# Winograd-style gate phase: slots for the raw activation and weight blocks, load timing of the weight pairs, and draining of the RWKV post tasks

A Trainium2 kernel in Tile, reviewed for correctness before it was run.

## The reference

~~~python
import jax, jax.numpy as jnp
from jax import lax
import numpy as np
D_MODEL = 1024
BATCH = 1
SEQ = 1024
DEPTH = 2
BRANCH_W = D_MODEL // 2
N_BRANCHES = 3
POOL_WINDOWS = (2, 4, 8, 16)
POOL_GROUPS = 4
POOL_GROUP_W = BRANCH_W // POOL_GROUPS
RET_HEADS = 4
RET_HEAD_DIM = BRANCH_W // RET_HEADS
RET_CHUNK = 128
ROPE_BASE = 10000.0
RWKV_HEAD_DIM = 64
RWKV_HEADS = BRANCH_W // RWKV_HEAD_DIM
RWKV_W_LORA = 64
RWKV_A_LORA = 64
RWKV_SHIFT_W = 3 * BRANCH_W + RWKV_W_LORA + RWKV_A_LORA
IN_SPLIT_SIZES = (BRANCH_W, BRANCH_W, BRANCH_W, BRANCH_W, BRANCH_W, BRANCH_W,
                  RWKV_SHIFT_W, BRANCH_W, N_BRANCHES * D_MODEL)
D_IN = sum(IN_SPLIT_SIZES)
NORM_EPS = 1e-6
RET_NORM_EPS = 1e-5
RWKV_NORM_EPS = 64e-5
kernel_name = "hybrid_pool_retention_rwkv7_gated_parallel"
def rms_norm(x, g):
    x32 = x.astype(jnp.float32)
    y = x32 * lax.rsqrt(jnp.mean(x32 * x32, axis=-1, keepdims=True) + NORM_EPS)
    return (y * g).astype(x.dtype)
def head_norm(x, eps):
    x32 = x.astype(jnp.float32)
    mu = jnp.mean(x32, axis=-1, keepdims=True)
    xc = x32 - mu
    var = jnp.mean(xc * xc, axis=-1, keepdims=True)
    return xc * lax.rsqrt(var + eps)
def causal_pool_mixer(u, pool_w, pool_scale):
    B, T, _ = u.shape
    u32 = u.astype(jnp.float32)
    cs_pad = jnp.pad(jnp.cumsum(u32, axis=1), ((0, 0), (1, 0), (0, 0)))
    t_idx = jnp.arange(T)
    outs = []
    for gi, w in enumerate(POOL_WINDOWS):
        sl = slice(gi * POOL_GROUP_W, (gi + 1) * POOL_GROUP_W)
        c = cs_pad[..., sl]
        lower = jnp.pad(c[:, :T + 1 - w], ((0, 0), (w - 1, 0), (0, 0)))
        win_sum = c[:, 1:] - lower
        count = jnp.minimum(t_idx + 1, w).astype(jnp.float32)[None, :, None]
        outs.append(win_sum / count - u32[..., sl])
    d = jnp.stack(outs, axis=2).astype(u.dtype)
    y = jnp.einsum('btgc,gcd->btgd', d, pool_w).reshape(B, T, BRANCH_W)
    return y * pool_scale
def rotary(x, positions):
    half = x.shape[-1] // 2
    freqs = ROPE_BASE ** (-jnp.arange(half, dtype=jnp.float32) / half)
    ang = positions.astype(jnp.float32)[..., None] * freqs
    cos = jnp.cos(ang)[:, :, None, :]
    sin = jnp.sin(ang)[:, :, None, :]
    x32 = x.astype(jnp.float32)
    x1, x2 = x32[..., :half], x32[..., half:]
    return jnp.concatenate([x1 * cos - x2 * sin, x1 * sin + x2 * cos], axis=-1)
def retention(q, k, v, positions, ret_norm_g):
    dtype = q.dtype
    B, T, _ = q.shape
    H, dh, C = RET_HEADS, RET_HEAD_DIM, RET_CHUNK
    N = T // C
    qh = rotary(q.reshape(B, T, H, dh), positions)
    kh = rotary(k.reshape(B, T, H, dh), positions) * (dh ** -0.5)
    vh = v.reshape(B, T, H, dh).astype(jnp.float32)
    def to_chunks(a):
        return a.reshape(B, N, C, H, dh).transpose(0, 3, 1, 2, 4)
    qc, kc, vc = to_chunks(qh), to_chunks(kh), to_chunks(vh)
    log_gamma = jnp.log1p(-(2.0 ** (-5.0 - jnp.arange(H, dtype=jnp.float32))))
    i = jnp.arange(C, dtype=jnp.float32)
    diff = i[:, None] - i[None, :]
    decay_mask = jnp.where(diff >= 0,
                           jnp.exp(log_gamma[:, None, None] * jnp.maximum(diff, 0.0)),
                           0.0)
    scores = jnp.einsum('bhnid,bhnjd->bhnij', qc, kc) * decay_mask[None, :, None]
    o_intra = jnp.einsum('bhnij,bhnje->bhnie', scores, vc)
    k_tail = kc * jnp.exp(log_gamma[:, None] * (C - 1 - i))[None, :, None, :, None]
    kv = jnp.einsum('bhnjd,bhnje->bhnde', k_tail, vc)
    chunk_decay = jnp.exp(log_gamma * C)[None, :, None, None]
    def step(R, kv_n):
        return chunk_decay * R + kv_n, R
    _, R_prev = lax.scan(step, jnp.zeros((B, H, dh, dh), jnp.float32), jnp.moveaxis(kv, 2, 0))
    R_prev = jnp.moveaxis(R_prev, 0, 2)
    q_dec = qc * jnp.exp(log_gamma[:, None] * (i + 1.0))[None, :, None, :, None]
    o = o_intra + jnp.einsum('bhnid,bhnde->bhnie', q_dec, R_prev)
    o = o.transpose(0, 2, 3, 1, 4).reshape(B, T, H, dh)
    o = head_norm(o, RET_NORM_EPS).reshape(B, T, BRANCH_W) * ret_norm_g
    return o.astype(dtype)
def rwkv7_time_mix(p, shift_mu, w0, w2, a0, a2, k_k, k_a, r_k, ln_w, ln_b):
    dtype = p.dtype
    B, T, _ = p.shape
    H, N = RWKV_HEADS, RWKV_HEAD_DIM
    p_prev = jnp.pad(p[:, :-1], ((0, 0), (1, 0), (0, 0)))
    p = p + (p_prev - p) * shift_mu
    split_pts = (BRANCH_W, BRANCH_W + RWKV_W_LORA, 2 * BRANCH_W + RWKV_W_LORA,
                 3 * BRANCH_W + RWKV_W_LORA)
    r, wl, k, v, al = jnp.split(p, split_pts, axis=-1)
    w = -jax.nn.softplus(-(w0 + jnp.tanh(wl) @ w2)) - 0.5
    decay = jnp.exp(-jnp.exp(w.astype(jnp.float32)))
    a = jax.nn.sigmoid(a0 + al @ a2)
    def heads(z):
        return z.reshape(B, T, H, N).astype(jnp.float32)
    kk = heads(k * k_k)
    kk = kk / jnp.maximum(jnp.sqrt(jnp.sum(kk * kk, axis=-1, keepdims=True)), 1e-12)
    k = k * (1.0 + (a - 1.0) * k_a)
    r_h, k_h, v_h, a_h, w_h = heads(r), heads(k), heads(v), heads(a), heads(decay)
    xs = tuple(jnp.moveaxis(z, 1, 0) for z in (r_h, w_h, k_h, v_h, -kk, kk * a_h))
    def step(S, inp):
        r_t, w_t, k_t, v_t, a_t, b_t = inp
        sa = jnp.einsum('bhvk,bhk->bhv', S, a_t)
        S = (S * w_t[:, :, None, :] + sa[..., None] * b_t[:, :, None, :]
             + v_t[..., None] * k_t[:, :, None, :])
        return S, jnp.einsum('bhvk,bhk->bhv', S, r_t)
    _, y = lax.scan(step, jnp.zeros((B, H, N, N), jnp.float32), xs)
    y = jnp.moveaxis(y, 0, 1)
    y = head_norm(y, RWKV_NORM_EPS).reshape(B, T, BRANCH_W) * ln_w + ln_b
    bonus = jnp.sum(r_h * k_h * r_k, axis=-1, keepdims=True) * v_h
    y = y + bonus.reshape(B, T, BRANCH_W)
    return y.astype(dtype)
def hybrid_layer(x, c_act, positions, norm_g, w_ada, b_ada, w_in, pool_w, pool_scale,
                 ret_norm_g, shift_mu, w0, w2, a0, a2, k_k, k_a, r_k, ln_w, ln_b,
                 w_branch, w_out):
    B, T, D = x.shape
    mod = c_act @ w_ada + b_ada
    shift, scale, gate = jnp.split(mod[:, None, :], 3, axis=-1)
    h = rms_norm(x, norm_g) * (1.0 + scale) + shift
    proj = h @ w_in
    points = np.cumsum(IN_SPLIT_SIZES)[:-1].tolist()
    pool_u, pool_g, q, k, v, ret_g, rw, rw_g, gate_logits = jnp.split(proj, points, axis=-1)
    o_pool = causal_pool_mixer(pool_u, pool_w, pool_scale) * jax.nn.silu(pool_g)
    o_ret = retention(q, k, v, positions, ret_norm_g) * jax.nn.silu(ret_g)
    o_rwkv = rwkv7_time_mix(rw, shift_mu, w0, w2, a0, a2, k_k, k_a, r_k,
                            ln_w, ln_b) * jax.nn.silu(rw_g)
    branches = jnp.stack([o_pool, o_ret, o_rwkv], axis=2)
    y = jnp.einsum('btnw,nwd->btnd', branches, w_branch)
    gates = jax.nn.sigmoid(gate_logits.reshape(B, T, N_BRANCHES, D))
    merged = jnp.sum(gates * y, axis=2)
    return x + gate * (merged @ w_out)
def setup_inputs(seed: int = 0) -> dict:
    key = jax.random.key(seed)
    ks = jax.random.split(key, 24)
    L, D, W = DEPTH, D_MODEL, BRANCH_W
    nrm = jax.random.normal
    f32 = jnp.float32
    return {
        "x": nrm(ks[0], (BATCH, SEQ, D), f32),
        "c": nrm(ks[1], (BATCH, D), f32),
        "positions": jnp.broadcast_to(jnp.arange(SEQ, dtype=jnp.int32), (BATCH, SEQ)),
        "norm_g": 1.0 + 0.05 * nrm(ks[2], (L, D), f32),
        "w_ada": 0.5 * D ** -0.5 * nrm(ks[3], (L, D, 3 * D), f32),
        "b_ada": 0.01 * nrm(ks[4], (L, 3 * D), f32),
        "w_in": D ** -0.5 * nrm(ks[5], (L, D, D_IN), f32),
        "pool_w": POOL_GROUP_W ** -0.5 * nrm(ks[6], (L, POOL_GROUPS, POOL_GROUP_W, POOL_GROUP_W), f32),
        "pool_scale": 1.0 + 0.1 * nrm(ks[7], (L, W), f32),
        "ret_norm_g": 1.0 + 0.05 * nrm(ks[8], (L, W), f32),
        "rwkv_shift_mu": jax.random.uniform(ks[9], (L, RWKV_SHIFT_W), f32),
        "rwkv_w0": jax.random.uniform(ks[10], (L, W), f32, -6.0, 1.0),
        "rwkv_w2": 0.5 * RWKV_W_LORA ** -0.5 * nrm(ks[11], (L, RWKV_W_LORA, W), f32),
        "rwkv_a0": 0.1 * nrm(ks[12], (L, W), f32),
        "rwkv_a2": 0.5 * RWKV_A_LORA ** -0.5 * nrm(ks[13], (L, RWKV_A_LORA, W), f32),
        "rwkv_k_k": 0.85 + 0.05 * nrm(ks[14], (L, W), f32),
        "rwkv_k_a": 1.0 + 0.05 * nrm(ks[15], (L, W), f32),
        "rwkv_r_k": 0.1 * nrm(ks[16], (L, RWKV_HEADS, RWKV_HEAD_DIM), f32),
        "rwkv_ln_w": 1.0 + 0.05 * nrm(ks[17], (L, W), f32),
        "rwkv_ln_b": 0.01 * nrm(ks[18], (L, W), f32),
        "w_branch": W ** -0.5 * nrm(ks[19], (L, N_BRANCHES, W, D), f32),
        "w_out": D ** -0.5 * nrm(ks[20], (L, D, D), f32),
        "final_g": 1.0 + 0.05 * nrm(ks[21], (D,), f32),
    }
def reference(x, c, positions, norm_g, w_ada, b_ada, w_in, pool_w, pool_scale, ret_norm_g,
              rwkv_shift_mu, rwkv_w0, rwkv_w2, rwkv_a0, rwkv_a2, rwkv_k_k, rwkv_k_a,
              rwkv_r_k, rwkv_ln_w, rwkv_ln_b, w_branch, w_out, final_g):
    c_act = jax.nn.silu(c)
    for l in range(DEPTH):
        x = hybrid_layer(x, c_act, positions, norm_g[l], w_ada[l], b_ada[l], w_in[l],
                         pool_w[l], pool_scale[l], ret_norm_g[l], rwkv_shift_mu[l],
                         rwkv_w0[l], rwkv_w2[l], rwkv_a0[l], rwkv_a2[l], rwkv_k_k[l],
                         rwkv_k_a[l], rwkv_r_k[l], rwkv_ln_w[l], rwkv_ln_b[l],
                         w_branch[l], w_out[l])
    return rms_norm(x, final_g)
_drawn_inputs = setup_inputs
def setup_inputs(seed=0):
    import zlib
    import numpy as np
    out = dict(_drawn_inputs(seed))
    spreads = {}
    factors = {'b_ada': 4.673,
     'pool_scale': 3.8,
     'ret_norm_g': 7.291,
     'rwkv_w2': 7.6,
     'rwkv_a0': 8.0,
     'rwkv_k_k': 4.199,
     'rwkv_k_a': 4.306,
     'rwkv_ln_w': 6.786,
     'rwkv_ln_b': 46.861}
    for name, (base, spread) in spreads.items():
        noise = np.random.default_rng([zlib.crc32(name.encode()), seed]).standard_normal(out[name].shape)
        drawn = base * np.exp(spread * noise) if base else spread * noise
        out[name] = __import__('jax').numpy.asarray(drawn.astype(out[name].dtype))
    for name, factor in factors.items():
        out[name] = (out[name] * factor).astype(out[name].dtype)
    return out
~~~

## The kernel before

This version deadlocked:

~~~text
DeadlockException: Deadlock detected!
Tile gs_1687_9188 (needed by I-9189, InstDMACopy from kernel.py::1494) is waiting for a slot of tag 'rk' of pool 'tp' (bufs=4); all of that tag's slots are held by gs_1600_8841, gs_1601_8843, gs_1649_9004, gs_1650_9006.
Tile gs_1713_9288 (needed by I-9289, InstDMACopy from kernel.py::1494) is waiting for a slot of tag 'vp' of pool 'tp' (bufs=2); all of that tag's slots are held by gs_1651_9008, gs_1652_9010.
Tile wh_1280_7427 (needed by I-7431, InstTensorCopy from kernel.py::482) is waiting for a slot of tag 'wh' of pool 'wp' (bufs=3); all of that tag's slots are held by wh_1255_7298, wh_1258_7304, wh_1277_7421.
Tile S_2522_13801 (needed by I-13803, InstMemset from kernel.py::902) is waiting for a slot of tag 'S' of pool 'sp' (bufs=2); all of that tag's slots are held by S_2230_12088, S_2231_12089.
Tile wraw_1359_7764 (needed by I-7765, InstDMACopy from kernel.py::1384) is waiting for a slot of tag 'mi' of pool 'tp' (bufs=8); all of that tag's slots are held by wraw_1292_7509, wraw_1293_7511, wraw_1294_7513, wraw_1295_7515, wraw_1318_7581, wraw_1319_7583, wraw_1320_7585, wraw_1321_7587.
Tile wr_1604_8847 (needed by I-8848, InstDMACopy from kernel.py::465) is waiting for a slot of tag 'wr' of pool 'wp' (bufs=3); all of that tag's slots are held by wr_1282_7429, wr_1583_8793, wr_1586_8799.
If the tiles on a line above must be live at the same time, raise bufs= for their tag or give some of them another tag.
[cut]
~~~

Parts that the change does not touch are left out, as marked.

~~~python
import math
from collections import deque
from contextlib import ExitStack
import concourse.bass as bass
import concourse.tile as tile
from concourse import mybir
from concourse._compat import with_exitstack
F32 = mybir.dt.float32
F32R = mybir.dt.float32r
I32 = mybir.dt.int32
AF = mybir.ActivationFunctionType
ALU = mybir.AluOpType
PSUM = bass.MemoryType.PSUM
DRAM = bass.MemoryType.DRAM
P = 128
D = 1024
T = 1024
L = 2
W = 512
HF = 512
NKT = D // P
WINDOWS = (2, 4, 8, 16)
RH = 4
CH = 64
KAPPA = math.exp(-0.5)
NORM_EPS = 1e-6
RET_EPS = 1e-5
RWKV_EPS = 64e-5
VEC = {}
# ... lines 30 to 37 left out
NVEC = _n
CST = {}
# ... lines 40 to 46 left out
NCST = _n
# ... lines 48 to 57 left out
ITEMS = [("lora",)]
# ... lines 59 to 63 left out
ADA = []
_n = 0
SHIFT, SCALE = {}, {}
# ... lines 67 to 75 left out
FIRST = [("lora",), ("k", 0), ("r", 0)]
EARLY = (4, 6, 8, 10, 12)
@with_exitstack
def trunk_kernel(ctx, tc, xT, cvec, pos, vecs, consts, w_ada, w_all, pool_w, lora_w, out):
    nc = tc.nc
    cp = ctx.enter_context(tc.tile_pool(name="cp", bufs=1))
    hp_ = ctx.enter_context(tc.tile_pool(name="hb", bufs=32))
    wp = ctx.enter_context(tc.tile_pool(name="wp", bufs=2))
    gp = ctx.enter_context(tc.tile_pool(name="gp", bufs=1))
    rp = ctx.enter_context(tc.tile_pool(name="rp", bufs=4))
    tp = ctx.enter_context(tc.tile_pool(name="tp", bufs=4))
    sp = ctx.enter_context(tc.tile_pool(name="sp", bufs=2))
    ps_a = ctx.enter_context(tc.tile_pool(name="psa", bufs=3, space=PSUM))
    ps_m = ctx.enter_context(tc.tile_pool(name="psm", bufs=2, space=PSUM))
    ps_c = ctx.enter_context(tc.tile_pool(name="psc", bufs=1, space=PSUM))
    dp = ctx.enter_context(tc.tile_pool(name="dp", bufs=1, space=DRAM))
    uid = [0]
    def gtile(s):
        return gp.tile([P, 32 * P + 8], F32, tag="G", name=nm(s))
# ... lines 95 to 98 left out
    def slot(tag, n, w=HF):
        def f(s, dt=F32):
            return tp.tile([P, w], dt, tag=tag, name=nm(s), bufs=n)
        return f
    t_rk = slot("rk", 4)
    t_lt = slot("lt", 4)
    t_ri = slot("ri", 14)
    t_mi = slot("mi", 8, HF + 16)
    t_mo = slot("mo", 4, HF + 16)
    t_vp = slot("vp", 2)
    t_cs = slot("cs", 3)
    mi = lambda s: t_mi(s)[:, 0:HF]
    mo = lambda s: t_mo(s)[:, 0:HF]
    def mx(s):
        t = ps_m.tile([P, HF], F32, tag="mx", name=nm(s))
# ... lines 114 to 117 left out
    two = ps_c.tile([P, 2 * HF], F32, tag="two", name="two")
# ... lines 119 to 122 left out
    def hb(s):
        return hp_.tile([P, HF], F32R, tag="hb", name=nm(s))
    def r8(s):
        return rp.tile([P, 2048], F32, tag="r8", name=nm(s))
    cact = cp.tile([P, 8], F32, name="cact")
    nc.sync.dma_start(out=cact, in_=cvec)
    o = CST["bone"]
    cst = cp.tile([P, o], F32, name="cst")
    bone = cp.tile([P, P], F32R, name="bone")
# ... lines 132 to 136 left out
    for l in range(L):
        v = cp.tile([P, NVEC], F32, name=f"vec{l}")
        vec.append(v)
    fixed = cp.tile([P, 4], F32, name="fixed")
# ... lines 141 to 144 left out
    xst = cp.tile([P, P], F32, name="xst")
    nc.gpsimd.memset(xst, 0.0)
    mod = [cp.tile([P, 24], F32, name=f"mod{l}") for l in range(L)]
    acoef = [cp.tile([P, 8], F32, name=f"acoef{l}") for l in range(L)]
    omu = [cp.tile([P, 13], F32, name=f"omu{l}") for l in range(L)]
    oka = [cp.tile([P, 4], F32, name=f"oka{l}") for l in range(L)]
# ... lines 151 to 169 left out
    def cond_act():
        cth = sp.tile([P, 8], F32, tag="mn", name=nm("cth"))
# ... lines 172 to 180 left out
    def ada(l, g, slot_, gap=2200, acc_=t_lt, ws=None):
        n = len(ADA[g][1])
        W_ = n * P
# ... lines 184 to 223 left out
    rope_d = dp.tile([3, P, HF], F32, name="rope_d")
    def rope_tables():
        yield 15000
        MAGIC = 12582912.0
        TWO_PI = 2.0 * math.pi
# ... lines 229 to 234 left out
        PI_F = 3.1415925
        for h in range(2):
            s = slice(h * HF, (h + 1) * HF)
            pi = t_mi("posi", I32)[:, 0:HF]
            tc.keep_in_program_order(nc.sync.dma_start(out=pi, in_=pos[:, s].to_broadcast([P, HF])))
            ang = mi("ang")
            nc.vector.tensor_copy(ang, pi)
            nc.vector.tensor_scalar_mul(ang, ang, cs("freq"))
            n = mi("nrot")
            for big in (4096.0, 1.0):
                nc.vector.tensor_scalar(n, ang, 1.0 / (TWO_PI * big), MAGIC, op0=ALU.mult, op1=ALU.add)
# ... lines 246 to 248 left out
                yield 6000
            m = mi("over")
            nc.vector.tensor_scalar_add(n, ang, math.pi / 2)
            nc.vector.tensor_scalar(m, n, math.pi, -TWO_PI, op0=ALU.is_gt, op1=ALU.mult)
# ... lines 253 to 261 left out
    xd = [dp.tile([8, 2, P, HF], F32, name=f"xd{l}") for l in range(1)]
    gd = dp.tile([3, 8, 2, P, HF], F32, name="gd")
    hd = [dp.tile([8, 2, P, HF], F32, name=f"hd{l}") for l in range(L)]
    od = [dp.tile([3, 4, 2, P, HF], F32, name=f"od{l}") for l in range(L)]
    names = ("norm", "post", "rwkv", "mix", "ada")
    lanes = {k: deque() for k in names}
    due = {k: 0.0 for k in names}
    clock = [0.0]
    ET = mybir.EngineType
# ... lines 271 to 319 left out
    def advance(k):
# ... lines 321 to 324 left out
        try:
            dt = next(q[0])
        except StopIteration:
            q.popleft()
# ... lines 329 to 345 left out
    def side(*gens):
        q = [[clock[0], g] for g in gens]
        while q:
# ... lines 349 to 353 left out
            try:
                dt = next(e[1])
            except StopIteration:
                q.remove(e)
                continue
            e[0] = max(e[0], clock[0]) + (dt or 0.0)
    def pump():
        for k in names:
            while lanes[k] and due[k] <= clock[0] and advance(k):
                pass
    def drain(*ks):
        while any(lanes[k] for k in ks):
            for k in ks:
# ... lines 367 to 430 left out
    planner = plan()
    assert [next(planner)[1] for _ in range(3)] == FIRST
    wready = deque()
    def wprep(big=False):
# ... lines 435 to 456 left out
        for j in range(2):
# ... lines 458 to 460 left out
            else:
                hi = wp.tile([P, HF], F32R, tag="wh", name=nm("wh"), bufs=3)
                lo = wp.tile([P, HF], F32R, tag="wl", name=nm("wl"), bufs=3)
            raw = wp.tile([P, HF], F32, tag="wr", name=nm("wr"), bufs=3)
# ... lines 465 to 478 left out
    def acc_ps():
        return ps_a.tile([P, HF], F32, tag="acc", name=nm("acc"))
# ... lines 481 to 493 left out
    def rstd_task(accs, res, late=True):
# ... lines 495 to 502 left out
        rn = sp.tile([P, 4], F32, tag="rn", name=nm("rn"))[:, 0:n]
# ... lines 504 to 561 left out
    def pool_task(l, g, u, sg):
        pw = [sp.tile([P, P], F32R, tag=f"pw{j}", name=nm("pw"), bufs=1) for j in range(2)]
# ... lines 564 to 567 left out
        XW = HF + 16
        for h in range(2):
            ux = u[h]
            cur, step = ux, 1
            while step < w:
                nxt = t_mo("pt")
                lo = 2 * step - 1
                nc.gpsimd.tensor_tensor(
                    nxt[:, lo:XW], cur[:, lo:XW], cur[:, lo - step : XW - step], op=ALU.add
                )
                cur = nxt
                step *= 2
            yield 1000 + 1900 * int(math.log2(w))
# ... lines 581 to 603 left out
    def layer_norm(y, n, w, eps, tile_, eng=nc.vector):
        y3 = y.rearrange("p (n w) -> p n w", w=w)
        mean = sp.tile([P, n], F32, tag="mn", name=nm("mn"))
        nc.vector.tensor_reduce(mean, y3, axis=mybir.AxisListType.X, op=ALU.add)
        nc.vector.tensor_scalar_mul(mean, mean, 1.0 / w)
        yc = tile_("yc")
        yc3 = yc.rearrange("p (n w) -> p n w", w=w)
        eng.tensor_tensor(
            yc3, y3, mean.unsqueeze(2).to_broadcast([P, n, w]), op=ALU.subtract
        )
        sq = tile_("ysq")
        nc.scalar.square(sq, yc)
        var = sp.tile([P, n], F32, tag="vr", name=nm("vr"))
# ... lines 617 to 622 left out
    def ret_task(l, hd, qT, kT, vT, sg):
# ... lines 624 to 629 left out
        for h in range(2):
# ... lines 631 to 656 left out
            R = []
            for c in range(4):
                R.append(prev)
                nx = sp.tile([P, P], F32, tag="R", name=nm("R"), bufs=4)
# ... lines 661 to 691 left out
    def rwkv_task(l, hp, kT, rT, vp, lt, lw):
        hc = slice(hp * P, (hp + 1) * P)
        AR = r8("AR").rearrange("p (c j t) -> p c j t", j=2, t=CH)
        BK = r8("BK").rearrange("p (c j t) -> p c j t", j=2, t=CH)
        Gf = gtile("G")
        G = Gf[:, 0 : 32 * P].rearrange("p (u n) -> p u n", n=P)
# ... lines 698 to 700 left out
        Z = r8("Z").rearrange("p (c n) -> p c n", n=P)
        pc = sp.tile([P, 16], F32, tag="pc", name=nm("pc"))
# ... lines 703 to 707 left out
        def prepare(h):
# ... lines 709 to 711 left out
            lora_mm(pss, lw, hc, lt[h])
            sg = t_ri("sg")
            nc.scalar.activation(sg, pss[0], AF.Tanh, bias=vv(l, "w0", hp), scale=0.5)
            yield 400
            aT = t_ri("aT")
            nc.scalar.activation(aT, pss[1], AF.Tanh, bias=vv(l, "a0", hp), scale=0.5)
            sq = t_ri("ksq")
            nc.scalar.activation(sq, kT[h], AF.Square, scale=vv(l, "k_k", hp))
            sqh = t_ri("ksh", F32R)
            nc.scalar.copy(sqh, sq)
            sql = t_ri("ksl", F32R)
            nc.vector.tensor_tensor(sql, sq, sqh.bitcast(F32), op=ALU.subtract)
            Lc = t_ri("Lc")
            for c in range(8):
                if c % 2 == 0:
# ... lines 727 to 769 left out
            nc.vector.scalar_tensor_tensor(rk, rT[h], vv(l, "r_k", hp), aT, op0=ALU.mult, op1=ALU.mult)
            rkh = t_ri("rkh", F32R)
            nc.scalar.copy(rkh, rk)
            rkl = t_ri("rkl", F32R)
            nc.gpsimd.tensor_tensor(rkl, rk, rkh.bitcast(F32), op=ALU.subtract)
            yield wait(vp[h])
# ... lines 776 to 784 left out
        def bonus(h):
# ... lines 786 to 788 left out
            mmul(ps, bone, rks[h][1], start=False, stop=True)
            bv = t_ri("bv")
            nc.vector.scalar_tensor_tensor(bv, ps, 0.5, vp[h], op0=ALU.mult, op1=ALU.mult)
            bvs.append(bv)
# ... lines 793 to 820 left out
        MT = r8("MT")
        M, T1, Lo = two[0:64, :], MT[0:64, 0:1024], MT[0:64, 1024:2048]
        AV = MT[64:128, :]
# ... lines 824 to 830 left out
        def invert():
# ... lines 832 to 840 left out
            M3, L3 = (x.rearrange("p (t s) -> p t s", s=32) for x in (M, Lo))
            tm = t_ri("tm")[0:64, :]
            for i in range(1, 31):
                n = 31 - i
# ... lines 845 to 899 left out
        SS = [sp.tile([P, P], F32, tag="S", name=nm("S"), bufs=2) for _ in range(2)]
# ... lines 901 to 904 left out
        for c in range(16):
            par = c % 2
            prog[(l, hp)] = c
            if c % 8 == 0:
                y = t_ri("y")
            S, Sn = SS[par], SS[1 - par]
            pcc = pc[:, c : c + 1]
            SP = sp.tile([P, P], F32, tag="SP", name=nm("SP"), bufs=1)
# ... lines 913 to 917 left out
            if c > 1:
                tc.add_manual_dep(
# ... lines 920 to 926 left out
            ch = ps_c.tile([P, HF], F32, tag="ch", name=nm("ch"))
# ... lines 928 to 953 left out
            if c % 8 == 7:
                h = c // 8
                yn = layer_norm(y, 8, 64, RWKV_EPS, t_ri, nc.gpsimd)
                posts[l, hp, h] = add("post", rwkv_post(l, hp, h, yn, bvs[h]))
    def rwkv_post(l, hp, h, yn, bv):
        yield 6500
        yield wait(yn, spare=3000)
        ps = mx("yt")
        for j in range(4):
            trans(ps[:, j * P : (j + 1) * P], yn[:, j * P : (j + 1) * P])
        ob = t_ri("wob")
        nc.vector.scalar_tensor_tensor(ob, ps, vv(l, "ln_w", hp), bv, op0=ALU.mult, op1=ALU.add)
        nc.sync.dma_start(out=od[l][2, hp, h], in_=ob)
        yield 100
    def shift_evac(l, mui, ps, h, am_prev, dst):
# ... lines 969 to 971 left out
        if h == 0:
            nc.gpsimd.memset(dst[:, 0:1], 0.0)
            carry = sp.tile([P, 1], F32, tag="carry", name=nm("carry"), bufs=6)
# ... lines 975 to 983 left out
    def rotary(ps, h, dst):
        for i in (h, 2):
            if rope[i] is None:
                rope[i] = t_cs("cs")
                nc.sync.dma_start(out=rope[i], in_=rope_d[i])
        sin = rope[2][64 * h : 64 * h + 64, :]
# ... lines 990 to 995 left out
    L_ = None
    def enter_layer(l):
        nonlocal L_
        rope[:] = [None, None, None]
        L_ = (l, {}, {}, [])
        L_[3].extend(lora_load(l))
    def lora_load(l):
        raw = wp.tile([P, W], F32, tag="wr", name=nm("lraw"), bufs=3)
        nc.sync.dma_start(out=raw, in_=lora_w[l])
        lw = [cp.tile([P, W], F32R, tag=f"lw{j}", name=nm("lw")) for j in range(2)]
# ... lines 1006 to 1010 left out
    def evac(item, ps, h):
# ... lines 1012 to 1020 left out
        elif kind in ("k", "r", "v"):
            i = item[1]
            mui = {"k": 0, "r": 4, "v": 8}[kind] + i
            if kind == "v":
                d = t_vp("vp")
            else:
                d = t_rk(kind)
            st.setdefault(item, [None, None])[h] = d
            ams[item] = shift_evac(l, mui, ps, h, ams.get(item), d)
# ... lines 1030 to 1032 left out
        elif kind == "wg":
            i = item[1]
            finish("rwkv", st[("task", i)])
            finish("post", posts[l, i, h])
            o = mo("ol")
            nc.sync.dma_start(out=o, in_=od[l][2, i, h])
# ... lines 1039 to 1056 left out
        elif kind in ("pg", "rg"):
            s = mi("silu")
            silu2(s, ps)
            st.setdefault(item, [None, None])[h] = s
# ... lines 1061 to 1066 left out
        elif kind in ("rq", "rk"):
            d = mi(kind)
            st.setdefault(item, [None, None])[h] = d
            rotary(ps, h, d)
        elif kind == "rv":
            d = mi("rv")
            st.setdefault(item, [None, None])[h] = d
            nc.scalar.copy(d, ps)
# ... lines 1075 to 1087 left out
    def xdma(h, *kts):
        for kt in kts:
            xt = (mi if h == 0 else t_ri if kt < 7 else t_rk)("x")
            nc.sync.dma_start(out=xt, in_=xT[kt, h])
            xin[h].append(xt)
# ... lines 1093 to 1109 left out
    def rstd(h):
        rn = sp.tile([P, 4], F32, tag="rn", name=nm("rn"))
# ... lines 1112 to 1118 left out
    def rstd_copy(h):
        rbs[h] = t_vp("rbs")
        nc.scalar.copy(rbs[h], rbc[h])
    def normed(h, *kts, eng=None):
# ... lines 1123 to 1134 left out
        h_cur[h].append((hi, lo))
    def low(eng, h, kt):
        hi, lo = h_cur[h][kt]
        eng.tensor_tensor(lo, xin[h][kt], hi.bitcast(F32), op=ALU.subtract)
    wraw = {}
    def wdma(j, *tiles):
        for i in tiles:
            if j == 0:
                wbig.append(r8("wbig"))
            wraw[j, i] = wp.tile([P, HF], F32, tag="wr", name=nm("wr"), bufs=3)
            nc.sync.dma_start(out=wraw[j, i], in_=w_all[0, i, j])
    def wsp(j, *tiles):
        for i in tiles:
            o = j * D
            hi, lo = wbig[i][:, o : o + HF].bitcast(F32R), wbig[i][:, o + HF : o + D].bitcast(F32R)
            split(wraw[j, i], hi, lo)
            wparts[i].append((hi, lo))
    def mms(h, kt, *tiles):
        r = h_cur[h][kt]
        for b, js in ((0, (0, 1)), (1, (0,))):
            for i in tiles or range(3):
                for j in js:
                    w = wparts[i][kt // 4][j][:, kt % 4 * P : kt % 4 * P + P]
                    mmul(acc6[h][i], w, r[b], start=kt == 0 and b == 0 and j == 0, stop=kt == 7 and b == 1)
    def steps(g, n):
        for _ in range(n):
            next(g)
    with tc.manual_schedule(engines={ET.PE, ET.DVE, ET.Activation, ET.Pool}):
        V, G_ = nc.vector, nc.gpsimd
        aw = [[] for _ in range(6)]
        gs = [ada(0, g, None, ws=aw[g]) for g in range(6)]
        def aload(g, n):
            ada_load(0, g, wada_slot, aw[g], n)
        def both(kt, eng=None):
            for h in range(2):
                affine(h, kt)
                low(eng or G_, h, kt)
        def astep(g, nxt=None):
            for _ in range(8):
                steps(gs[g], 1)
                if nxt is not None:
                    aload(nxt, 1)
        cond_act()
        xdma(0, *range(8))
        nc.sync.dma_start(out=cst, in_=consts[:, 0 : CST["bone"]])
        nc.sync.dma_start(out=vec[0], in_=vecs[0])
        xdma(1, *range(8))
        wdma(0, 0)
        aload(0, 4)
        wdma(0, 1, 2)
        aload(1, 4)
        for g, n in ((2, 4), (3, 2)):
            for _ in range(n):
                w = wp.tile([P, HF], F32, tag=("wh", "wl")[_ % 2], name=nm("wada"), bufs=3)
                ada_load(0, g, lambda _: w, aw[g], 1)
        sq(0, *range(8))
        sums(0)
        sq(1, 0, 1, 2)
        rstd(0)
        rstd_bc(0)
        derive(0)
        sq(1, 3, 4, 5, 6)
        rstd_copy(0)
        normed(0, 2, 3, eng=G_)
        normed(0, 0)
        sq(1, 7)
        sums(1)
        wsp(0, 0)
        normed(0, 4, eng=G_)
        normed(0, 1)
        steps(gs[0], 6)
        rstd(1)
        steps(gs[0], 3)
        aload(3, 2)
        rstd_bc(1)
        wsp(0, 1, 2)
        steps(gs[1], 2)
        affine(0, 0)
        steps(gs[1], 1)
        normed(1, 0)
        low(V, 0, 0)
        affine(1, 0)
        steps(gs[1], 2)
        normed(1, 1)
        low(V, 1, 0)
        steps(gs[1], 3)
        rstd_copy(1)
        acc6[0] = [acc_ps() for _ in range(3)]
        mms(0, 0)
        normed(1, 2, 3)
        acc6[1] = [ps_c.tile([P, HF], F32, tag="ch", name=nm("acc")), cyt(), cyt()]
        mms(1, 0, 0, 1)
        steps(gs[1], 1)
        mms(1, 0, 2)
        normed(0, 5, 6, eng=G_)
        both(1)
        wdma(1, 0, 1, 2)
        aload(4, 6)
        steps(gs[2], 8)
        mms(0, 1)
        mms(1, 1, 0, 1)
        steps(gs[2], 1)
        mms(1, 1, 2)
        wsp(1, 0)
        normed(0, 7, eng=G_)
        both(2)
        steps(gs[3], 8)
        aload(4, 2)
        mms(0, 2)
        mms(1, 2, 0, 1)
        steps(gs[3], 1)
        mms(1, 2, 2)
        wsp(1, 1)
        both(3)
        wsp(1, 2)
        normed(1, 4, eng=G_)
        astep(4, 5)
        mms(0, 3)
        mms(1, 3, 0, 1)
        steps(gs[4], 1)
        mms(1, 3, 2)
        both(4)
        normed(1, 5, eng=G_)
        both(5)
        astep(5)
        mms(0, 4)
        mms(1, 4)
        normed(1, 6, 7, eng=V)
        mms(0, 5)
        mms(1, 5, 0, 1)
        steps(gs[5], 1)
        mms(1, 5, 2)
        both(6, V)
        both(7, V)
        wprep(True)
        wprep()
        mms(0, 6)
        mms(0, 7)
        mms(1, 6)
        mms(1, 7)
    seen[0] = len(nc.cur_bb.bb.instructions)
    for h in range(2):
        for kt in range(8):
            nc.sync.dma_start(out=hd[0][kt, h], in_=xin[h][kt])
    L_ = (0, {}, {}, [])
    L_[3].extend(lora_load(0))
    for i in range(3):
        evac(FIRST[i], acc6[0][i], 0)
    for i in range(3):
        evac(FIRST[i], acc6[1][i], 1)
    wprep()
    setup_rest()
    add("mix", rope_tables())
    late_ada = [(0, g) for g in (6, 7)] + [(1, g) for g in range(8)]
    for l in range(L):
        if l:
            enter_layer(l)
        hs = h_cur
        def in_tile(ws, h):
            ps = acc_ps()
            for j in range(2):
                mm3(ps, ws[j], hs[h][4 * j : 4 * j + 4], j == 0, j == 1)
            return ps
        def in_tile2(ws):
            pss = [acc_ps(), acc_ps()]
            for j in range(2):
                for h in range(2):
                    mm3(pss[h], ws[j], hs[h][4 * j : 4 * j + 4], j == 0, j == 1)
            return pss
        if l:
            first = [wready.popleft() for _ in range(3)]
            assert [it for it, _ in first] == FIRST
            for h in range(2):
                finish("norm", ntask[h])
                for it, ws in first:
                    if h == 1 and it == first[0][0]:
                        wprep()
                    evac(it, in_tile(ws, h), h)
        while wready[0][0] != ("merge",):
            it, ws = wready.popleft()
            if ws is None:
                clock[0] = max(clock[0], min((due[k] for k in names if lanes[k]), default=0.0))
                pump()
                wprep()
                continue
            wprep()
            for h, ps in enumerate(in_tile2(ws)):
                evac(it, ps, h)
        wready.popleft()
        drain("rwkv", "mix")
        gate_ada = []
        add("ada", iter([6000]))
        while late_ada:
            task = add("ada", ada(*late_ada.pop(0), t_lt))
            if len(gate_ada) < 2:
                gate_ada.append(task)
        TT = [[] for _ in range(4)]
        raws = []
        def load_h(kt, tile_):
            for k, h in ((kt, 0), (kt, 1), (kt + 4, 0), (kt + 4, 1)):
                x = tile_("traw")
                nc.sync.dma_start(out=x, in_=hd[l][k, h])
                raws.append(x)
        def form(f, room):
            sub = lambda o, x, y: nc.vector.tensor_tensor(o, x, y, op=ALU.subtract)
            for kt in range(4):
                b11, b12, b21, b22 = raws[4 * kt : 4 * kt + 4]
                if f == 0:
                    sub(b11, b12, b11)
                elif f == 1:
                    sub(b12, b22, b12)
                    sub(b22, b22, b11)
                elif f == 3:
                    sub(b21, b21, b22)
                x = (b11, b22, b12, b21)[f]
                hi, lo = room(kt)
                split(x, hi, lo, nc.vector if kt % 2 else nc.gpsimd)
                TT[f].append((hi, lo))
                yield 1300
        for kt in range(4):
            load_h(kt, mi if kt < 2 else t_ri)
        def roomy(n):
            t = []
            def room(kt):
                if n == 2:
                    if kt == 0:
                        t.append(gtile("T"))
                    o = 2 * kt * HF
                elif n < 2:
                    if kt % 2 == 0:
                        t.append(r8("T"))
                    o = kt % 2 * D
                else:
                    return hb("thi"), hb("tlo")
                return t[-1][:, o : o + HF].bitcast(F32R), t[-1][:, o + HF : o + D].bitcast(F32R)
            return room
        tasks = [add("norm", form(f, roomy(f))) for f in range(3)]
        while wready[0][0][0] != "forms":
            it, ws = wready.popleft()
            wprep()
            for h, ps in enumerate(in_tile2(ws)):
                evac(it, ps, h)
        pairs = wready.popleft()[0][1]
        tasks.append(add("norm", form(3, roomy(3))))
        def loads(p):
            a, b = p
            r = []
            for it, j in ((a, 0), (b, 0), (b, 1), (a, 1)):
                r.append(mi("wraw"))
                nc.sync.dma_start(out=r[-1], in_=w_all[l, ITEMS.index(it), j])
            return r
        def wsplit(x):
            hi = wp.tile([P, HF], F32R, tag="wh", name=nm("wh"), bufs=3)
            lo = wp.tile([P, HF], F32R, tag="wl", name=nm("wl"), bufs=3)
            split(x, hi, lo)
            return hi, lo
        def wforms():
            def comb(x, y, op):
                t = t_ri("wsum")
                nc.vector.tensor_tensor(t, x, y, op=op)
                return t
            nxt = loads(pairs[0])
            for i in range(len(pairs)):
                a11, a21, a22, a12 = nxt
                yield wsplit(a11)
                s1 = comb(a21, a22, ALU.add)
                yield wsplit(s1)
                s2 = comb(s1, a11, ALU.subtract)
                yield wsplit(s2)
                if i + 1 < len(pairs):
                    nxt = loads(pairs[i + 1])
                yield wsplit(a12)
                yield wsplit(comb(a11, a21, ALU.subtract))
                yield wsplit(comb(a12, s2, ALU.subtract))
                yield wsplit(a22)
        ready_w = deque()
        source = wforms()
        def prod(ps, b, first):
            while len(ready_w) < 3:
                w = next(source, None)
                if w is None:
                    break
                ready_w.append(w)
            if len(ready_w) == 1:
                wprep()
            w = ready_w.popleft()
            settle()
            if not first:
                clock[0] = max(clock[0], ready.get(ps.tensor.name, 0.0))
            for k in range(4):
                ks = slice(k * P, (k + 1) * P)
                for j, (x, y) in enumerate(((w[0], b[k][0]), (w[0], b[k][1]), (w[1], b[k][0]))):
                    mmul(ps, x[:, ks], y, start=first and k + j == 0, stop=k == 3 and j == 2, skip_group_check=True)
                    pump()
        b11, b21, b22 = hs[0][0:4], hs[0][4:8], hs[1][4:8]
        t_cc = t_ri
        for p, (ia, ib) in enumerate(pairs):
            last = p + 1 == len(pairs)
            ca = acc_ps()
            prod(ca, b11, True)
            cd, cb = acc_ps(), acc_ps()
            nc.scalar.copy(cb, ca)
            for f in range(1 if p == 0 else 0):
                finish("norm", tasks[0])
            prod(cd, TT[0], True)
            s5 = t_cc("s5")
            nc.scalar.copy(s5, cd)
            if p == 0:
                finish("norm", tasks[1])
            prod(cb, TT[1], False)
            s2 = t_cc("s2")
            nc.scalar.copy(s2, cb)
            prod(ca, b21, False)
            evac(ia, ca, 0)
            if p == 0:
                finish("norm", tasks[2])
            prod(cb, TT[2], False)
            nc.vector.tensor_tensor(s5, cb, s5, op=ALU.add)
            evac(ib, s5, 1)
            prod(cd, b22, False)
            nc.vector.tensor_tensor(s2, cd, s2, op=ALU.add)
            evac(ia, s2, 1)
            if p == 0:
                finish("norm", tasks[3])
            prod(cb, TT[3], False)
            evac(ib, cb, 0)
        merged = None
        gates = {}
        def slots_o(n, h):
            if (n, h) in ((0, 0), (1, 1)):
                return [t_ri("oz") for _ in range(8)]
            if (n, h) in ((0, 1), (2, 0)):
                return [mi("oy") for _ in range(8)]
            G = gtile("oG")
            return [G[:, i * HF : (i + 1) * HF] for i in range(8)]
        def load_o(n, h):
            at_ = slots_o(n, h)
            for kt in range(4):
                o = mo("ol")
                nc.sync.dma_start(out=o, in_=od[l][n, kt, h])
                hi, lo = (x.bitcast(F32R) for x in at_[2 * kt : 2 * kt + 2])
                split(o, hi, lo)
                osplit[n][h].append((hi, lo))
                yield 1250
        gs_free = [t_ri] * 6 + [t_rk] * 4 + [t_vp] * 2 + [t_cs] * 2
        gs_used = {}
        def gate_tile(key):
            gs_used[key] = gs_free.pop(0)
            gates[key] = gs_used[key]("gs")
            return gates[key]
        brs = deque((n, d) for n in range(3) for d in (0, 2, 4, 6))
        def prefetch():
            for j in range(min(2, len(brs))):
                n, d0 = brs[j]
                for d in (d0, d0 + 1):
                    if (n, d, 0) not in gates:
                        if j and len(gs_free) < 7:
                            return
                        for h in range(2):
                            nc.sync.dma_start(out=gate_tile((n, d, h)), in_=gd[n, d, h])
        osplit = [[[], []] for _ in range(3)]
        unsplit = deque()
        otask = {}
        def next_o(n, h):
            if n < 3:
                otask[n, h] = add("norm", load_o(n, h))
        for nh in ((0, 0), (0, 1), (1, 0)):
            next_o(*nh)
        mt = [r8("mrg") for _ in range(4)]
        merged = [[None, None] for _ in range(8)]
        while wready[0][0][0] != "out":
            it, ws = wready.popleft()
            prefetch()
            wprep()
            if it[0] == "wg":
                for h, ps in enumerate(in_tile2(ws)):
                    evac(it, ps, h)
            elif it[0] == "gate":
                n, d = it[1], it[2]
                gleft[l] -= 1
                for h, ps in enumerate(in_tile2(ws)):
                    nc.scalar.activation(gate_tile((n, d, h)), ps, AF.Tanh, scale=0.5)
            else:
                n, d0 = it[1], it[2]
                assert brs.popleft() == (n, d0)
                if (n, d0) == (1, 4):
                    next_o(2, 0)
                for d, h in [(d, h) for h in range(2) for d in (d0, d0 + 1)]:
                    finish("norm", otask[n, h])
                    if d0 == 6 and (d, h) == (d0, 1):
                        next_o(n + 1, 1)
                    ps = acc_ps()
                    mm3(ps, ws[d - d0], osplit[n][h], True, True)
                    o = (d % 2) * T + h * HF
                    m = mt[d // 2][:, o : o + HF]
                    s = gates.pop((n, d, h))
                    if n == 0:
                        nc.vector.scalar_tensor_tensor(m, s, 1.0, ps, op0=ALU.add, op1=ALU.mult)
                    else:
                        nc.vector.scalar_tensor_tensor(s, s, 1.0, ps, op0=ALU.add, op1=ALU.mult)
                        (nc.vector if n == 2 else nc.gpsimd).tensor_tensor(m, m, s, op=ALU.add)
                    gs_free.append(gs_used.pop((n, d, h)))
                    merged[d][h] = m
                    if n == 2:
                        unsplit.append((d, h))
                    while unsplit and gleft[l] == 0:
                        d_, h_ = unsplit.popleft()
                        a, b = hb("mhi"), hb("mlo")
                        split(merged[d_][h_], a, b, nc.vector)
                        merged[d_][h_] = (a, b)
        if l:
            drain("ada")
        for task in gate_ada:
            finish("ada", task)
        h_next = [[], []]
        ntask = [None, None]
        if l + 1 < L:
            parts = [(0, slice(0, HF)), (1, slice(0, HF))]
        else:
            parts = [(0, slice(0, HF)), (1, slice(0, HF // 2)), (1, slice(HF // 2, HF))]
        for part, (h, sl) in enumerate(parts):
            if sl.start == 0:
                xs = [None] * 8
                acc = t_rk("ssum")
            for i, d in enumerate(out_order(l, part)):
                it, ws = wready.popleft()
                assert it == ("out", d, part)
                last = (i, h) == (7, 1)
                while last and len(wready) < 3 and l + 1 < L:
                    wprep(big=True)
                if not last:
                    wprep()
                    if kept(l) and part:
                        while len(wready) < 2 and wready[-1][0][:2] != ("out", 7):
                            wprep()
                if sl.start == 0:
                    xr = (mi if h == 0 else t_ri if d < 7 else t_rk)("xres")
                    src = xT if l == 0 else xd[0]
                    nc.sync.dma_start(out=xr, in_=src[d, h])
                    xs[d] = xr
                xr = xs[d][:, sl]
                ps = acc_ps()[:, 0 : xr.free_size()]
                for j in range(2):
                    rhs = [[m[:, sl] for m in merged[k][h]] for k in range(4 * j, 4 * j + 4)]
                    mm3(ps, ws[j], rhs, j == 0, j == 1)
                nc.vector.scalar_tensor_tensor(
                    xr, ps, mod[l][:, 16 + d : 17 + d], xr, op0=ALU.mult, op1=ALU.add
                )
                if l + 1 < L:
                    nc.sync.dma_start(out=xd[0][d, h], in_=xr)
                if d == 7:
                    sq = mo("sq")[:, sl]
                    nc.vector.tensor_tensor(sq, xr, xr, op=ALU.mult)
                    if l + 1 == L:
                        warm = sp.tile([P, 4], F32, tag="rn", name=nm("warm"))[:, 0:1]
                        nc.scalar.activation(warm, acc[:, 0:1], AF.Sqrt)
                else:
                    sq_acc(acc[:, sl], xr, i == 0)
                if l + 1 == L:
                    nc.scalar.activation(xr, xr, AF.Copy, scale=vv(0, "final_g", d))
            if l + 1 < L:
                drain("ada")
                ntask[h] = add("norm", norm_task(l + 1, xs, [acc, sq], h_next[h], 2500 + 2500 * h, h))
            else:
                add("norm", final_task(list(xs), [acc[:, sl], sq], h, sl))
        drain("norm") if l + 1 == L else None
        h_cur = h_next
def _pack(inputs):
    import numpy as np
    f = lambda k: np.ascontiguousarray(np.asarray(inputs[k]))
    arr = {}
    x = f("x").reshape(T, D)
    arr["xT"] = np.ascontiguousarray(x.T.reshape(8, P, 2, HF).transpose(0, 2, 1, 3))
    arr["cvec"] = np.ascontiguousarray(f("c").reshape(8, P).T)
    arr["pos"] = f("positions").reshape(1, T)
# ... lines 1610 to 1676 left out
_INS = ["xT", "cvec", "pos", "vecs", "consts", "w_ada", "w_all", "pool_w", "lora_w"]
def kernel(**inputs):
# ... lines 1679 to 1683 left out
    args = [
        nc.dram_tensor(f"in_{k}", arrays[k].shape, mybir.dt.from_np(arrays[k].dtype), kind="ExternalInput").ap()
        for k in _INS
    ]
    o = nc.dram_tensor("out_t", (8, 2, P, HF), F32, kind="ExternalOutput").ap()
# ... lines 1689 to 1694 left out
~~~

## The change

The gate projections after the `("forms", pairs)` marker use a seven-product block scheme that needs raw activation blocks (`traw`) and raw weight blocks (`wraw`). The change spreads these over idle slots. The third activation row moves from `ri` to `vp` and `cs`, and weight pairs alternate between `rk` and `mi`, so that one pair can load while the other is split. The next pair is loaded later, just before `a22` is split, and the RWKV post tasks are drained before the phase begins, so that slots rotate freely.

~~~diff
--- before.py
+++ after.py
@@ -1331,9 +1331,9 @@
         TT = [[] for _ in range(4)]
         raws = []
         def load_h(kt, tile_):
             for k, h in ((kt, 0), (kt, 1), (kt + 4, 0), (kt + 4, 1)):
-                x = tile_("traw")
+                x = (next(tile_) if kt == 2 else tile_)("traw")
                 nc.sync.dma_start(out=x, in_=hd[l][k, h])
                 raws.append(x)
         def form(f, room):
             sub = lambda o, x, y: nc.vector.tensor_tensor(o, x, y, op=ALU.subtract)
@@ -1351,9 +1351,9 @@
                 split(x, hi, lo, nc.vector if kt % 2 else nc.gpsimd)
                 TT[f].append((hi, lo))
                 yield 1300
         for kt in range(4):
-            load_h(kt, mi if kt < 2 else t_ri)
+            load_h(kt, mi if kt < 2 else t_ri if kt == 3 else iter((t_vp, t_vp, t_cs, t_cs)))
         def roomy(n):
             t = []
             def room(kt):
                 if n == 2:
@@ -1375,13 +1375,14 @@
             for h, ps in enumerate(in_tile2(ws)):
                 evac(it, ps, h)
         pairs = wready.popleft()[0][1]
         tasks.append(add("norm", form(3, roomy(3))))
-        def loads(p):
-            a, b = p
+        drain("post")
+        def loads(i):
+            a, b = pairs[i]
             r = []
             for it, j in ((a, 0), (b, 0), (b, 1), (a, 1)):
-                r.append(mi("wraw"))
+                r.append((mi if i % 2 else t_rk)("wraw"))
                 nc.sync.dma_start(out=r[-1], in_=w_all[l, ITEMS.index(it), j])
             return r
         def wsplit(x):
             hi = wp.tile([P, HF], F32R, tag="wh", name=nm("wh"), bufs=3)
@@ -1392,21 +1393,21 @@
             def comb(x, y, op):
                 t = t_ri("wsum")
                 nc.vector.tensor_tensor(t, x, y, op=op)
                 return t
-            nxt = loads(pairs[0])
+            nxt = loads(0)
             for i in range(len(pairs)):
                 a11, a21, a22, a12 = nxt
                 yield wsplit(a11)
                 s1 = comb(a21, a22, ALU.add)
                 yield wsplit(s1)
                 s2 = comb(s1, a11, ALU.subtract)
                 yield wsplit(s2)
-                if i + 1 < len(pairs):
-                    nxt = loads(pairs[i + 1])
                 yield wsplit(a12)
                 yield wsplit(comb(a11, a21, ALU.subtract))
                 yield wsplit(comb(a12, s2, ALU.subtract))
+                if i + 1 < len(pairs):
+                    nxt = loads(i + 1)
                 yield wsplit(a22)
         ready_w = deque()
         source = wforms()
         def prod(ps, b, first):
~~~

## The check

The check is the build for the chip, then a run in the instruction-level simulator with its race detector on. The run must end, and the outputs must be finite and agree with the reference within bounds. The ways it can end:

A. it passes
B. a data race: two accesses to the same memory (SBUF, PSUM or DRAM) that nothing orders, a PSUM bank conflict among them
C. a semaphore race: a wait that different increments can meet, or an increment or clear that is not ordered with a wait and can change what the wait sees
D. deadlock or hang: instructions wait on each other for ever, whether the build finds the cycle, the simulator stops, or the run times out
E. NaN or inf turns up in an output or on the way
F. wrong values: finite, but they differ from the reference by more than the check allows
G. a read of memory that was never written or still holds another tile's data, or an access out of bounds
H. the build refuses the kernel: no space, an operand or instruction that the hardware rules do not allow, or a check of the builder such as low-precision accumulation
I. the chip stops the program with an error

## The review, before the run

**Slots the change touches**

- `traw`: rows 0 and 1 take all 8 `mi` slots. Row 2 takes 2 of 2 `vp` and 2 of 3 `cs`; its iterator yields exactly the four functions that `load_h` asks for. Row 3 takes 4 of 14 `ri`. Earlier `vp` and `cs` users lie before `drain("rwkv", "mix")`. Safe as far as shown.
- `wraw`: even pairs use 4 `rk`, odd pairs 4 `mi`. `loads(i + 1)` takes from the same tag as pair i-1, whose seven splits are all emitted by then. Safe by count.
- The odd pairs need `mi` back from `traw`, and `form(3)` must run before all 8 slots are free. It needs 8 `hb` slots from `hs[1][0:4]`, which fall free after the last `in_tile2`. Safe.
- `gs` tiles in `rk`, `vp` and `cs` are written later in code than every `wraw`. Safe by order.
- `drain("post")` emits the remaining `wob` writes ahead of the `wsum` tiles. Harmless.
- The `comb` arithmetic is unchanged. Moving `loads` changes only when the data is fetched.

**The least trusted place: `wh`, 3 slots, which the change leaves alone**

In the old report the earliest blocked instruction is I-7431, the split copy into `wh_1280`. Its holders are `wh_1255`, `wh_1258` and `wh_1277`. Every other blocked instruction listed is later: 7765, 8848, 9189, 9289, 13803. Dependencies point backward in code, so everything before 7431 was scheduled.

The numbering identifies the owners. One `wprep` makes two groups of wh, wl, wr, DMA, copy and subtract, six ids each. So 1255/1258 are one item A, and 1277/1280 the next item B. The next `wr` tile in the report is 1583, in the `wprep` near the end of the products. B's was therefore the last `wprep` before the forms, and B is consumed after them.

Could A be the last item before the forms? Its `in_tile2` would need only finished weights, `hs` and `acc` slots. The report lists no `acc` wait, so those matmuls would have run and freed 1255 and 1258.

The eight `mi` holders agree. `wraw_1292` to `1295` and `1318` to `1321` have replaced all eight `traw`. So `form(3)` ran on rows 0 and 1, and the last `in_tile2` before the forms had released `hs` tiles. A is thus also an item consumed after the forms.

The cycle follows:

1. A holds two `wh` slots, B holds one, and B's second half waits at the head of the tag.
2. `wsplit` in `wforms` takes its `hi` from the same tag: `tag="wh", ..., bufs=3`. Its first tile comes after `wh_1280` and gets no slot.
3. `prod(ca, b11, True)` waits for that split.
4. A is popped only in `while wready[0][0][0] != "out"`, after all products. Its PSUM tile comes from `acc_ps()`, behind `ca`, `cd` and `cb` in the `acc` tag's order.
5. So A is never consumed and `wh` is never released.

The `mi`, `wr`, `rk` and `vp` lines follow from this. Unsplit `wraw` fills `mi`, B's unsplit raw half fills one `wr`, and prefetched gates fill `rk` and `vp`.

The change alters neither `wprep`, the depth of `wready` at the forms, the `wh` count, nor the tag in `wsplit`. `drain("post")` calls no `wprep`. A and B are prepared before the altered lines can matter, so the same three slots are still held at the first `wsplit`. The only doubt is the omitted part of `wprep` and the planner, but the report fixes their effect.

**Other risks**

Tile orders accesses, so a data or semaphore race is unlikely. Shapes and dtypes of the moved tiles match (`[P, HF]` F32). Numerics and uninitialised reads matter only if the build completes.

A 0.10, B 0.01, C 0.01, D 0.84, E 0.005, F 0.015, G 0.01, H 0.01, I 0.00.

Forecast: D.

## The result

The version deadlocked.

~~~text
DeadlockException: Deadlock detected!
Tile wraw_1372_7830 (needed by I-7831, InstDMACopy from kernel.py::1385) is waiting for a slot of tag 'rk' of pool 'tp' (bufs=4); all of that tag's slots are held by wraw_1292_7509, wraw_1293_7511, wraw_1294_7513, wraw_1295_7515.
Tile S_2522_13801 (needed by I-13803, InstMemset from kernel.py::902) is waiting for a slot of tag 'S' of pool 'sp' (bufs=2); all of that tag's slots are held by S_2230_12088, S_2231_12089.
Tile wh_1280_7427 (needed by I-7431, InstTensorCopy from kernel.py::482) is waiting for a slot of tag 'wh' of pool 'wp' (bufs=3); all of that tag's slots are held by wh_1255_7298, wh_1258_7304, wh_1277_7421.
Tile wraw_1483_8348 (needed by I-8349, InstDMACopy from kernel.py::1385) is waiting for a slot of tag 'mi' of pool 'tp' (bufs=8); all of that tag's slots are held by wraw_1333_7652, wraw_1334_7654, wraw_1335_7656, wraw_1336_7658, wraw_1409_8003, wraw_1410_8005, wraw_1411_8007, wraw_1412_8009.
Tile wr_1604_8847 (needed by I-8848, InstDMACopy from kernel.py::465) is waiting for a slot of tag 'wr' of pool 'wp' (bufs=3); all of that tag's slots are held by wr_1282_7429, wr_1583_8793, wr_1586_8799.
Tile gs_1713_9288 (needed by I-9289, InstDMACopy from kernel.py::1495) is waiting for a slot of tag 'vp' of pool 'tp' (bufs=2); all of that tag's slots are held by gs_1651_9008, gs_1652_9010.
If the tiles on a line above must be live at the same time, raise bufs= for their tag or give some of them another tag.
  line 1690, in kernel: with tile.TileContext(nc) as tc:
~~~

## The repair

A later version passed the same check. Against the failing version:

~~~diff
--- before.py
+++ after.py
@@ -426,18 +426,20 @@
         yield ("forms", [(rest[i], rest[i + 1]) for i in range(0, len(rest), 2)])
         for n in range(3):
             yield from BR(n, 0, 2, 4, 6)
         for part in range(2 + (l + 1 == L)):
             yield from [("out", d, part) for d in out_order(l, part)]
     planner = plan()
     assert [next(planner)[1] for _ in range(3)] == FIRST
     wready = deque()
     def wprep(big=False):
+        if wready and wready[-1][0][0] == "forms":
+            return
         for l, it in planner:
             if it[0] not in ("merge", "idle", "forms"):
                 break
             wready.append((it, None))
             if it[0] != "merge":
                 return
         else:
             return
         t = None
~~~

## Why

**The lines**

`wprep` prepares weights ahead of their use, and an item that takes the `else:` branch shown (the other branch is left out) takes two `wh` tiles from `wp.tile([P, HF], F32R, tag="wh", name=nm("wh"), bufs=3)`. When the planner yields "forms", `wprep` appends the marker and returns. Nothing stops the next call from passing the marker and preparing an item from `BR`. The products after the marker split their weights in `wsplit`, which uses the same `wh` tag.

**How far ahead**

Three `wprep` calls are shown before the main loop, and in layer 0 each later pop up to the forms marker is paired with one, apart from the merge marker. The `("merge",)` marker adds one entry and is popped without a call. The queue therefore holds three entries when `while wready[0][0][0] != "forms"` ends: the marker, an item A and an item B. Two items need four `wh` tiles and there are three.

The message agrees. `wh_1255` and `wh_1258` are A's two halves and `wh_1277` is B's first. `wh_1280` is B's second, with its raw block in `wr_1282`.

**Code order and the wait**

1. `wh_1255`, `wh_1258` and `wh_1277` come first and hold all three slots.
2. `wh_1280` comes next and waits. It needs a half of A, or B's first half, to be consumed.
3. The `wh` tiles of `wsplit` come after `wh_1280` in the same tag, so they get no slot before it.
4. `prod(ca, b11, True)` needs the first such split, so `ca` is never written.
5. A is popped only in `while wready[0][0][0] != "out"`, after every product. Its output is an `acc` tile, first written later than `ca` in that tag's order, so its matmuls cannot start.

Items are consumed in a different order from the one in which their slots are claimed. That closes the cycle.

**The other lines of the message**

- `wraw_1292` to `wraw_1295` are pair 0 in `rk`, held because some of their `wsplit` or `comb` reads have not run. `wraw_1372` is pair 2, next in that tag.
- `mi` holds `wraw_1333` to `wraw_1336` and `wraw_1409` to `wraw_1412`, which are pairs 1 and 3. `wraw_1483` is pair 5.
- `wr_1583` and `wr_1586` fit the item that `prod` prepares when `len(ready_w) == 1`. `wr_1604` follows it.
- The `gs` tiles are gates loaded ahead for branch products that are never reached. The `S` line belongs to a later recurrence.

The `wh`, `wr` and `S` lines are the same, number for number, before and after the change. What the change moved in the message is which slots the unsplit `wraw` and the gates fill.

**The repair**

The guard `if wready and wready[-1][0][0] == "forms":` with its `return` is the whole repair. While the marker is last, no item behind it claims `wh`, `wl` or `wr`. Items before the marker are consumed before the first product, so their slots come free for `wsplit`. When the marker is popped the queue is empty, and `wprep` works again at the last product, behind the last split in code order. Claim order and use order then agree. This cures the cycle and does not merely silence the check. The later version passed.

The change under review (`t_vp`, `t_cs`, alternating `rk` and `mi`, `drain("post")`, the later `loads`) neither caused nor cured the fault.

**Not settled**

Whether the guard alone would have repaired the version before the change is not run. Raising `bufs` of `wh` is not run either. The bodies of `plan` and part of `wprep` are left out. What the shorter lookahead costs in time is not shown.

## On a chip

The build raises the exception, so no program from this version reaches a chip. The cycle is real and not an over-strict check: with tiles of one tag taking their slots in code order, there is no order in which those waits can be met, and the Trainium skill's page on debugging hangs gives an unsatisfiable set of dependencies as a cause of kernel hangs.

## The review in hindsight

The review named the letter and the cause. The deciding step was "Its first tile comes after `wh_1280` and gets no slot", joined to "A is popped only in `while wready[0][0][0] != "out"`, after all products". It then asked whether the diff touched that cycle, instead of trusting that the moved `wraw` slots would answer the earlier message. The new message repeats the `wh` line unchanged.

Its proof that A lies after the forms is indirect: it rests on a missing `acc` line and on which `mi` tiles had been replaced. Both hold up. In particular, released `hs[1][0:4]` tiles mean the last item's first half was already used.

A shorter proof needs the lines of `wprep` that handle the markers, which were left out before the review and are printed in the repair. Three `wprep` calls before the main loop and, in layer 0, one per pop up to the forms marker (the merge marker adds and removes one entry) leave three entries in `wready`, and the forms marker is one of them. That gives two items behind the marker and four `wh` tiles against three slots, without the report.

## What to carry to other kernels

When a prefetch queue and another code section take tiles from the same tag, compare the order in which slots are claimed with the order in which tiles are consumed. A marker that takes a queue entry but no slots can let prefetch run past it, so count how many real items sit behind it and multiply by tiles per item. After a deadlock, start from the earliest blocked instruction in code order, and check whether the change alters that line's holders, its slot count or what the holders wait for. Lines about later tiles may be mere consequences, and moving their slots then leaves the cycle in place.
